# A change to a kernel

A Trainium2 kernel in Tile for eight cores. Each change is traced through the code before it is run; then its result is given, and at the end why.

## The inputs

From the reference program:

~~~python
D_MODEL = 1024
BATCH = 1
SEQ = 1024
DEPTH = 1
HEAD_DIM = 64
SWA_HEADS = 8
SWA_KV_HEADS = 2
SWA_WINDOW = 128
DSA_HEADS = 8
DSA_KV_RANK = 128
IDX_HEADS = 8
IDX_DIM = 64
IDX_TOPK_MAX = 256
DSA_QBLOCK = 128
REL_BUCKETS = 32
REL_MAX_DIST = 128
N_SELF_HEADS = SWA_HEADS + DSA_HEADS
MEM_LEN = 256
MEM_HEADS = 4
MEM_HEAD_DIM = D_MODEL // MEM_HEADS
D_FF = 4 * D_MODEL
DN_ALPHA = (2.0 * DEPTH) ** 0.25
DN_BETA = (8.0 * DEPTH) ** -0.25
LN_EPS = 1e-5
NEG_INF = -1e30
IN_SPLITS = (SWA_HEADS * HEAD_DIM,
             SWA_KV_HEADS * HEAD_DIM,
             SWA_KV_HEADS * HEAD_DIM,
             DSA_HEADS * HEAD_DIM,
             DSA_KV_RANK,
             IDX_HEADS * IDX_DIM,
             IDX_DIM,
             IDX_HEADS)
D_IN = sum(IN_SPLITS)
MIX_WIDTH = (SWA_HEADS + DSA_HEADS) * HEAD_DIM
kernel_name = "hybrid_swa_sink_dsa_deepnorm_block"
~~~

The reference program's inputs, by name, type and shape, before any split over the cores:

~~~text
x: bfloat16 [1, 1024, 1024]
mem: bfloat16 [1, 256, 1024]
ln_emb_g: bfloat16 [1024]
ln_emb_b: bfloat16 [1024]
w_in: bfloat16 [1, 1024, 1992]
b_in: bfloat16 [1, 1992]
swa_sinks: bfloat16 [1, 8]
dsa_kv_norm_g: bfloat16 [1, 128]
dsa_w_uk: bfloat16 [1, 8, 128, 64]
dsa_w_uv: bfloat16 [1, 8, 128, 64]
idx_k_ln_g: bfloat16 [1, 64]
idx_k_ln_b: bfloat16 [1, 64]
rel_bias: bfloat16 [32, 16]
w_o: bfloat16 [1, 1024, 1024]
b_o: bfloat16 [1, 1024]
ln1_g: bfloat16 [1, 1024]
ln1_b: bfloat16 [1, 1024]
xa_wq: bfloat16 [1, 1024, 1024]
xa_bq: bfloat16 [1, 1024]
xa_wkv: bfloat16 [1, 1024, 2048]
xa_bkv: bfloat16 [1, 2048]
xa_wo: bfloat16 [1, 1024, 1024]
xa_bo: bfloat16 [1, 1024]
ln2_g: bfloat16 [1, 1024]
ln2_b: bfloat16 [1, 1024]
w_up: bfloat16 [1, 1024, 4096]
b_up: bfloat16 [1, 4096]
w_down: bfloat16 [1, 4096, 1024]
b_down: bfloat16 [1, 1024]
ln3_g: bfloat16 [1, 1024]
ln3_b: bfloat16 [1, 1024]
~~~

## The kernel

This version passes the check below.

~~~python
import math
import numpy as np
import ml_dtypes
import concourse.bass as bass
from concourse import mybir
BF = mybir.dt.bfloat16
F32 = mybir.dt.float32
F16 = mybir.dt.float16
AF = mybir.ActivationFunctionType
ALU = mybir.AluOpType
AX = mybir.AxisListType
NBF = ml_dtypes.bfloat16
T, D, W, DFF = 1024, 1024, 128, 4096
EPS = 1e-5
NEG = -1e30
ALPHA = 2.0 ** 0.25
RG = [list(range(8))]
TOPK = 256
WIN = 2.0 ** -10
C_QA, C_KA, C_VA, C_QB, C_CB, C_IQ, C_IK = 0, 512, 640, 768, 1280, 1408, 1920
def input_shard_spec():
    four = ("core_a", "core_b")
    return {
        "mem": (None, "hbm", None),
        "xa_wq": (None, None, four),
        "xa_bq": (None, four),
        "xa_wo": (None, four, None),
    }
def _bucket(dist):
    n = np.maximum(dist, 0)
    nf = np.maximum(n, 1).astype(np.float32)
    large = 16 + (np.log(nf / np.float32(16)) / np.float32(math.log(8.0)) * np.float32(16)).astype(np.int32)
    return np.where(n < 16, n, np.minimum(large, 31))
def _tables():
    eye = np.eye(128, dtype=np.float32)
    a_hi = np.float32(NBF(ALPHA))
    a_lo = np.float32(ALPHA) - a_hi
    q = np.arange(128)
    E = np.zeros((128, 8, 8, 16), np.float32)
    for i in range(8):
        for j in range(16):
            E[16 * i + j, i, :, j] = 1
    J16 = (q[:, None] % 16 == np.arange(16)[None]).astype(np.float32)
    G = (q[:, None] // 16 == np.arange(8)[None]).astype(np.float32)
    ident = eye.astype(NBF)
    stat = np.concatenate([a_hi * eye, a_lo * eye, E.reshape(128, 1024), J16, G], axis=1).astype(NBF)
    per = np.zeros((8, 128, 1024 + 256 + 1024), np.float32)
    key = (128 * np.arange(8)[:, None, None] + np.arange(8)[None, :, None] + 8 * np.arange(16)[None, None, :]).reshape(-1)
    s = key[:256]
    for r in range(8):
        OH = np.zeros((4, 32, 4, 256), np.float32)
        for jl in range(4):
            for g in range(4):
                b = _bucket(r + 8 * (4 * g + jl) + 128 - s)
                OH[jl, b, g, np.arange(256)] = 1
        per[r, :, 0:1024] = OH.reshape(128, 1024)
        rel = (r + 8 * (q % 16))[:, None] + 128 - s[None]
        per[r, :, 1024:1280] = np.where((rel >= 0) & (rel < W), 0, NEG)
        t = 8 * q + r
        per[r, :, 1280:2304] = np.where(key[None] <= t[:, None], 0, NEG)
    bis = np.zeros((128, 19, 2), np.float32)
    for m, N in enumerate((8, 11)):
        for n in range(N):
            h = 0.25 * 0.5 ** n
            bis[:, 8 * m + n] = (-h / 2, h / 2) if n < N - 1 else (-h - WIN * (m == 0), -WIN * (m == 0))
    return ident, stat, per.astype(NBF).reshape(8 * 128, 2304), bis.reshape(128, 38)
def kernel(tc, ins, outs):
    nc = tc.nc
    pid = nc.sync.partition_id()
    t_ident, t_stat, t_per, t_bis = _tables()
    d_ident = nc.inline_tensor(t_ident, name="c_ident")
    d_stat = nc.inline_tensor(t_stat, name="c_stat")
    d_per = nc.inline_tensor(t_per, name="c_per")
    d_bis = nc.inline_tensor(t_bis, name="c_bis")
    mm = nc.tensor.matmul
    dma = nc.sync.dma_start
    def gate(after, inst):
        tc.add_manual_dep(inst.ins, after.ins.name, mybir.DependencyInfo(mybir.DependencyClass.Sync, mybir.DependencyReason.DATA), reason="gate")
    def after(anchor, inst):
        tc.add_manual_dep(inst.ins, anchor.ins.name, mybir.DependencyInfo(mybir.DependencyClass.NoSync, mybir.DependencyReason.DATA), reason="order")
    import contextlib
    with contextlib.ExitStack() as es:
        per_ = es.enter_context(tc.sbuf_pool(name="persist", bufs=1))
        sm = es.enter_context(tc.sbuf_pool(name="small", bufs=2))
        ps = es.enter_context(tc.psum_pool(name="ps", bufs=1))
        def bank(name, dt=F32):
            return ps.tile([128, 512 if dt == F32 else 1024], dt, name=name, tag="b", bufs=4)
        def wide(name):
            return ps.tile([128, 1024], F32, name=name, tag="w", bufs=2)
        ident = per_.tile([128, 128], BF, name="ident")
        stat = per_.tile([128, 1304], BF, name="stat")
        aI = [stat[:, 0:128], stat[:, 128:256]]
        E = stat[:, 256:1280]
        J16 = stat[:, 1280:1296]
        G8 = stat[:, 1296:1304]
        ones = per_.tile([128, 128], BF, name="ones")
        neghalf = per_.tile([128, 1], F32, name="neghalf")
        pcol = per_.tile([128, 96], F32, name="pcol")
        nc.vector.memset(ones[:], 1.0)
        nc.vector.memset(neghalf[:], -0.5)
        AB = per_.tile([128, 8, 2176], BF, name="AB")
        xT0 = per_.tile([128, 8, 128], BF, name="xT0", tag="xT", bufs=2)
        mixT = per_.tile([128, 8, 128], BF, name="mixT")
        big = es.enter_context(tc.sbuf_pool(name="big", bufs=1))
        place = {}
        class Zone:
            def __init__(self, start, size):
                self.at, self.end = start, start + size
            def tile(self, shape, dt, name, over=None):
                if over is not None:
                    place[name] = place[over[0]] + over[1]
                    return big.tile(shape, dt, name=name, offset=place[name])
                n = int(np.prod(shape[1:])) * (4 if dt == F32 else 2)
                n = (n + 31) // 32 * 32
                t = big.tile(shape, dt, name=name, offset=self.at)
                place[name] = self.at
                self.at += n
                assert self.at <= self.end, (name, self.at, self.end)
                return t
        ZA, ZB = 66048, 64 * 1024
        za, zb = Zone(0, ZA), Zone(ZA, ZB)
        zc_ = Zone(ZA + ZB, 16384)
        brow = zb.tile([1, 1992], BF, name="brow")
        wo_sb = zc_.tile([128, 8, 1024], BF, name="wo_sb")
        x_sb = za.tile([128, 1024], BF, name="x_sb")
        wi = za.tile([128, 8, 1992], BF, name="wi")
        wA = zb.tile([128, 8, 200], BF, name="wA")
        brA = zb.tile([1, 200], BF, name="brA")
        percore = zb.tile([128, 2304], BF, name="percore")
        OH, BM, CM = percore[:, 0:1024], percore[:, 1024:1280], percore[:, 1280:2304]
        bis = zb.tile([128, 38], F32, name="bis")
        prow = za.tile([96, 128], BF, name="prow")
        prow0 = za.tile([32, 128], BF, name="prow0")
        igb = za.tile([128, 2, 64], BF, name="igb")
        b3row = per_.tile([128, 1024], BF, name="b3row")
        qa_ = nc.scalar.dma_start
        qp = nc.gpsimd.dma_start
        def rows(q, tile, dst, src):
            n = src.shape[0] // 128
            q(out=tile[dst:dst + n, :], in_=src.rearrange("(k p) -> k p", p=128))
        dma(out=x_sb[:], in_=ins["x"][0].rearrange("(p r) d -> p r d", r=8)[:, bass.ds(pid, 1), :].rearrange("p o d -> p (o d)"))
        wv = ins["w_in"][0].rearrange("(k p) n -> p k n", p=128)
        def load_wi(c0, c1):
            return dma(out=wi[:, :, c0:c1], in_=wv[:, :, c0:c1])
        IQ = zb.tile([128, 8, 128], BF, name="IQ")
        QA = zb.tile([128, 8, 128], BF, name="QA")
        Sel = zb.tile([128, 8 * 144], BF, name="Sel")
        relL = zb.tile([128, 2, 528], BF, name="relL")
        negt = zb.tile([128, 128], BF, name="negt")
        ABm = zb.tile([128, 2176], BF, name="ABm")
        wuv = zb.tile([128, 8, 128], BF, name="wuv")
        nc.vector.memset(prow0[:], 0.0)
        nc.vector.memset(prow[:], 0.0)
        qa_(out=ident[:], in_=d_ident[:])
        rows(qa_, prow0, 0, ins["ln_emb_g"][:])
        rows(qa_, prow0, 8, ins["ln_emb_b"][:])
        rows(qa_, prow0, 16, ins["dsa_kv_norm_g"][0])
        qp(out=brA[:, 0:128], in_=ins["b_in"][:, C_CB:C_CB + 128])
        qp(out=brA[:, 128:200], in_=ins["b_in"][:, C_IK:1992])
        qp(out=igb[:, 0, :], in_=ins["idx_k_ln_g"][:, :].to_broadcast([128, 64]))
        qp(out=igb[:, 1, :], in_=ins["idx_k_ln_b"][:, :].to_broadcast([128, 64]))
        qp(out=brow[:], in_=ins["b_in"][:, :])
        dma(out=wA[:, :, 0:128], in_=wv[:, :, C_CB:C_CB + 128])
        dma(out=wA[:, :, 128:200], in_=wv[:, :, C_IK:1992])
        load_wi(C_KA, C_KA + 256)
        load_wi(C_IQ, C_IQ + 512)
        dma(out=stat[:], in_=d_stat[:])
        load_wi(C_QA, C_QA + 512)
        dma(out=percore[:], in_=d_per[:, :].rearrange("(r p) n -> r p n", p=128)[bass.ds(pid, 1)].rearrange("o p n -> (o p) n"))
        qp(out=bis[:], in_=d_bis[:])
        load_wi(C_QB, C_QB + 512)
        wukin = za.tile([128, 8, 64], BF, name="wukin")
        rel4 = za.tile([128, 16], BF, name="rel4")
        sink_b = za.tile([128, 2], BF, name="sink_b")
        hd = nc.sync.snap(pid // 2)
        wkv = za.tile([128, 8, 2, 256], BF, name="wkv")
        wkvv = ins["xa_wkv"][0].rearrange("(k p) (t h d) -> t p k h d", p=128, t=2, h=4)
        bkv = za.tile([1, 2, 256], BF, name="bkv")
        mem_sb = za.tile([128, 1024], BF, name="mem_sb")
        wq_sb = za.tile([128, 8, 256], BF, name="wq_sb")
        xwo = za.tile([128, 2, 1024], BF, name="xwo")
        def mem_loads(anchor):
            def dma(**kw):
                i_ = nc.sync.dma_start(**kw)
                gate(anchor, i_)
                return i_
            first = []
            for t in range(2):
                first.append(dma(out=wkv[:, :, t, :], in_=wkvv[t][:, :, bass.ds(hd, 1), :].rearrange("p k o d -> p k (o d)")))
                dma(out=bkv[:, t, :], in_=ins["xa_bkv"][0].rearrange("(t h d) -> t h d", t=2, h=4)[t, bass.ds(hd, 1), :])
            dma(out=mem_sb[:], in_=ins["mem"][0])
            dma(out=wq_sb[:], in_=ins["xa_wq"][0].rearrange("(k p) n -> p k n", p=128))
            dma(out=xwo[:], in_=ins["xa_wo"][0].rearrange("(k p) n -> p k n", p=128))
        def late_loads(anchor):
            def dma(**kw):
                gate(anchor, nc.sync.dma_start(**kw))
            for jl in range(4):
                dma(out=rel4[32 * jl:32 * jl + 32, :], in_=ins["rel_bias"][:, :])
            dma(out=sink_b[:, 0:1], in_=ins["swa_sinks"][0].unsqueeze(1).unsqueeze(1).to_broadcast([8, 16, 1]))
            dma(out=sink_b[:, 1:2], in_=ins["rel_bias"][31, 8:16].unsqueeze(1).unsqueeze(1).to_broadcast([8, 16, 1]))
            rows(dma, prow, 64, ins["xa_bq"][0])
            dma(out=wukin[:], in_=ins["dsa_w_uk"][0].rearrange("a c d -> c a d"))
            for g in range(2):
                for t in range(2):
                    dma(out=wo_sb[64 * g:64 * g + 64, 4 * t:4 * t + 4, :],
                        in_=ins["w_o"][0, 512 * t + 256 * g:512 * t + 256 * g + 256, :].rearrange("(a d) n -> d a n", d=64))
            for g in range(2):
                dma(out=wuv[:, 4 * g:4 * g + 4, 64 * g:64 * g + 64], in_=ins["dsa_w_uv"][0, 4 * g:4 * g + 4].rearrange("a c d -> c a d"))
            rows(dma, prow, 0, ins["ln1_g"][0])
            rows(dma, prow, 8, ins["ln1_b"][0])
            rows(dma, prow, 16, ins["ln2_g"][0])
            rows(dma, prow, 24, ins["ln2_b"][0])
            rows(dma, prow, 32, ins["b_up"][0])
            for n, k in enumerate(("b_o", "xa_bo", "b_down")):
                dma(out=b3row[32 * n:32 * n + 1, :], in_=ins[k][:, :])
        def warm(n, anchor, src):
            wb = bank("wb")
            for _ in range(n):
                i_ = mm(wb[:], lhsT=ident[:], rhs=src, start=True, stop=True)
                if anchor is not None:
                    after(anchor, i_)
            return i_
        def stats_of(srcs, eps=EPS):
            st = sm.tile([128, len(srcs), 6], F32, name="st")
            for n, s_ in enumerate(srcs):
                nc.vector.bn_stats(st[:, n, :], s_)
            mv = sm.tile([128, 2], F32, name="mv")
            nc.vector.bn_aggr(mv[:], st[:])
            ve = sm.tile([128, 1], F32, name="ve")
            nc.vector.tensor_scalar(ve[:], mv[:, 1:2], eps, None, ALU.add)
            rs = sm.tile([128, 1], F32, name="rs")
            nc.gpsimd.tensor_tensor(rs[:], ve[:], neghalf[:], ALU.pow)
            return mv, rs
        KO = (0, 5, 1, 6, 2, 7, 3, 4)
        def normalize_T(src, gcol, bcol, xT):
            mv, rs = stats_of([src[:, 0:512], src[:, 512:1024]])
            nm = sm.tile([128, 1], F32, name="nm")
            nc.vector.tensor_scalar(nm[:], mv[:, 0:1], rs[:], -1.0, ALU.mult, ALU.mult)
            z = sm.tile([128, 1024], BF, name="z", tag="pp", bufs=3)
            nc.vector.tensor_scalar(z[:, 0:512], src[:, 0:512], mv[:, 0:1], rs[:], ALU.subtract, ALU.mult)
            nc.scalar.activation(z[:, 512:1024], src[:, 512:1024], AF.Identity, bias=nm[:], scale=rs[:])
            pts = [bank("ptz", BF), bank("ptz", BF)]
            for k in KO:
                h, kk = (0, k) if k < 5 else (1, k - 5)
                lt = nc.tensor.transpose(pts[h][:, kk * 128:(kk + 1) * 128], z[:, k * 128:(k + 1) * 128], ident[:])
            for k in KO:
                h, kk = (0, k) if k < 5 else (1, k - 5)
                o, i_ = xT[:, k, :], pts[h][:, kk * 128:(kk + 1) * 128]
                if h == 0:
                    nc.vector.tensor_scalar(o, i_, pcol[:, gcol + k:gcol + k + 1], pcol[:, bcol + k:bcol + k + 1], ALU.mult, ALU.add)
                else:
                    nc.scalar.activation(o, i_, AF.Identity, bias=pcol[:, bcol + k:bcol + k + 1], scale=pcol[:, gcol + k:gcol + k + 1])
            return lt
        def residual_bias(y, xT, bias):
            for c in range(2):
                mm(y[:, c * 512:(c + 1) * 512], lhsT=ones[32 * bias:32 * bias + 1, :], rhs=b3row[32 * bias:32 * bias + 1, c * 512:(c + 1) * 512], start=True, stop=False)
            for k in range(8):
                for a in aI:
                    lr = mm(y[:, k * 128:(k + 1) * 128], lhsT=xT[:, k, :], rhs=a, start=False, stop=False)
            return lr
        identf = zb.tile([128, 128], F32, name="identf")
        nc.vector.tensor_copy(identf[:], ident[:])
        pc0 = zb.tile([128, 32], F32, name="pc0")
        pp = bank("pp", BF)
        nc.tensor.transpose(pp[:, 0:32], prow0[:], ident[0:32, 0:32])
        nc.vector.tensor_copy(pc0[:], pp[:, 0:32])
        xL0 = zb.tile([128, 8, 128], BF, name="xL0")
        t32 = zb.tile([128, 8, 128], F32, name="t32")
        z32 = zb.tile([128, 1024], F32, name="z32")
        w0 = warm(8, None, x_sb[:, 0:512])
        mv, rs = stats_of([x_sb[:, 0:512], x_sb[:, 512:1024]])
        nm = sm.tile([128, 1], F32, name="nm")
        nc.vector.tensor_scalar(nm[:], mv[:, 0:1], rs[:], -1.0, ALU.mult, ALU.mult)
        nc.vector.tensor_scalar(z32[:, 0:512], x_sb[:, 0:512], mv[:, 0:1], rs[:], ALU.subtract, ALU.mult)
        nc.scalar.activation(z32[:, 512:1024], x_sb[:, 512:1024], AF.Identity, bias=nm[:], scale=rs[:])
        ptz = wide("ptz32")
        for k in range(8):
            tz = nc.tensor.transpose(ptz[:, k * 128:(k + 1) * 128], z32[:, k * 128:(k + 1) * 128], identf[:])
        warm(11, tz, x_sb[:, 0:512])
        for t_, v_ in ((Sel, 0.0), (QA, 0.0), (relL, 0.0), (negt, NEG), (wuv, 0.0)):
            nc.vector.memset(t_[:], v_)
        nc.vector.memset(ABm[:, 2048:2176], 0.0)
        for kk in range(4):
            for h in range(2):
                k = 4 * h + kk
                i_ = ptz[:, k * 128:(k + 1) * 128]
                gk, bk = pc0[:, k:k + 1], pc0[:, 8 + k:9 + k]
                if h == 0:
                    nc.vector.tensor_scalar(t32[:, k, :], i_, gk, bk, ALU.mult, ALU.add)
                else:
                    nc.scalar.activation(t32[:, k, :], i_, AF.Identity, bias=bk, scale=gk)
        nc.vector.tensor_copy(xT0[:, 0:4, :], t32[:, 0:4, :])
        nc.scalar.copy(xT0[:, 4:8, :], t32[:, 4:8, :])
        for k in range(0, 8, 4):
            nc.vector.tensor_tensor(xL0[:, k:k + 4, :], t32[:, k:k + 4, :], xT0[:, k:k + 4, :], ALU.subtract)
        xs = (xT0, xL0)
        pa = bank("pa")
        mm(pa[:, 0:200], lhsT=ones[0:1, 0:128], rhs=brA[0:1, :], start=True, stop=False)
        pi = bank("pi")
        steps_ = [("b", 0, 0)] + [("a", 0, k) for k in range(8)] + [("i", 0, k) for k in range(4)] + [("a", 1, k) for k in range(8)]
        steps_ += [("i", 0, k) for k in range(4, 8)] + [("i", 1, k) for k in range(8)]
        prev = None
        for w_, n, k in steps_:
            if w_ == "b":
                cur = mm(pi[:], lhsT=ones[0:1, 0:128], rhs=brow[0:1, C_IQ:C_IQ + 512], start=True, stop=False)
            elif w_ == "a":
                cur = mm(pa[:, 0:200], lhsT=xs[n][:, k, :], rhs=wA[:, k, :], start=False, stop=(n == 1 and k == 7))
            else:
                cur = mm(pi[:], lhsT=xs[n][:, k, :], rhs=wi[:, k, C_IQ:C_IQ + 512], start=False, stop=(n == 1 and k == 7))
            if prev is not None:
                after(prev, cur)
            prev = cur
        zc = za.tile([128, 512], BF, name="zc")
        ik32 = za.tile([128, 2, 64], F32, name="ik32")
        mv, rs = stats_of([pa[:, 128:192]])
        nc.vector.scalar_tensor_tensor(ik32[:, 0, :], pa[:, 128:192], mv[:, 0:1], igb[:, 0, :], ALU.subtract, ALU.mult)
        nc.vector.scalar_tensor_tensor(ik32[:, 1, :], ik32[:, 0, :], rs[:], igb[:, 1, :], ALU.mult, ALU.add)
        ikv = ik32[:, 1, :].unsqueeze(1).to_broadcast([128, 2, 64])
        zk = zc[:, 0:256].rearrange("p (l t d) -> p l t d", l=2, t=2)
        nc.vector.tensor_copy(zk[:, 0], ikv)
        nc.vector.tensor_tensor(zk[:, 1], ikv, zk[:, 0], ALU.subtract)
        pz = bank("pz", BF)
        mine1 = za.tile([128, 256], BF, name="mine1")
        mine2 = za.tile([128, 3, 128], BF, name="mine2")
        nc.tensor.transpose(pz[:, 0:128], zc[:, 0:128], ident[:])
        nc.tensor.transpose(pz[:, 128:256], zc[:, 128:256], ident[:])
        m1 = nc.vector.tensor_copy(mine1[:], pz[:, 0:256])
        ev1 = zb.tile([128, 8, 256], BF, name="ev1")
        ev2 = zb.tile([128, 8, 384], BF, name="ev2")
        def trigger():
            for i_ in reversed(nc.cur_bb.bb.instructions):
                if 'Broadcast' in type(i_).__name__:
                    return i_
        def allgather(dst, src):
            with tc.collective(replica_groups=RG, shared_outs=[dst], sems=1) as cc:
                (recv,) = cc.sems
                cc.remote_dma_broadcast_einops(dst, src, remote_sem=recv, repeat="R p f -> S p R f")
                cc.wait_inc(recv, 16, acquire=[dst])
        allgather(ev1[:], mine1[:])
        tick = sm.tile([1, 1], F32, name="tick")
        tk = nc.gpsimd.memset(tick[:], 0.0)
        tc.add_manual_dep(tk.ins, trigger().name, mybir.DependencyInfo(mybir.DependencyClass.NoSync, mybir.DependencyReason.DATA), reason="order")
        mem_loads(tk)
        sq = sm.tile([128, 128], F32, name="sq")
        ss = sm.tile([128, 1], F32, name="ss")
        nc.scalar.activation(sq[:], pa[:, 0:128], AF.Square, accum_out=ss[:])
        ve2 = sm.tile([128, 1], F32, name="ve2")
        nc.vector.tensor_scalar(ve2[:], ss[:], 1.0 / 128, EPS, ALU.mult, ALU.add)
        rs2 = sm.tile([128, 1], F32, name="rs2")
        p_rs2 = nc.gpsimd.tensor_tensor(rs2[:], ve2[:], neghalf[:], ALU.pow)
        nc.scalar.activation(zc[:, 256:384], pa[:, 0:128], AF.Identity, scale=rs2[:])
        nc.tensor.transpose(pz[:, 256:384], zc[:, 256:384], ident[:])
        nc.scalar.mul(mine2[:, 0, :], pz[:, 256:384], pc0[:, 16:17])
        sgn = za.tile([128, 8], F32, name="sgn")
        aiw = za.tile([128, 8], F32, name="aiw")
        nc.vector.tensor_scalar(sgn[:], pa[:, 192:200], 0.0, 2.0, ALU.is_ge, ALU.mult)
        nc.vector.tensor_scalar(sgn[:], sgn[:], -1.0, None, ALU.add)
        nc.vector.tensor_tensor(aiw[:], pa[:, 192:200], sgn[:], ALU.mult)
        def proj_T(out, col):
            mm(out, lhsT=brow[0:1, col:col + 128], rhs=ones[0:1, 0:128], start=True, stop=False)
            for k in range(8):
                mm(out, lhsT=wi[:, k, col:col + 128], rhs=xT0[:, k, :], start=False, stop=k == 7)
        def proj_heads(col, anchor=None):
            out = bank("pq")
            for a in range(4):
                o = out[:, a * 128:(a + 1) * 128]
                i_ = mm(o, lhsT=brow[0:1, col + a * 128:col + a * 128 + 128], rhs=ones[0:1, 0:128], start=True, stop=False)
                if anchor is not None:
                    after(anchor, i_)
                for k in range(8):
                    mm(o, lhsT=wi[:, k, col + a * 128:col + a * 128 + 128], rhs=xT0[:, k, :], start=False, stop=k == 7)
            return out
        def by_head(t):
            return t[:].rearrange("p i (h j) -> p h i j", j=16)
        pk = bank("pk")
        proj_T(pk[:, 0:128], C_KA)
        proj_T(pk[:, 128:256], C_VA)
        m2 = nc.scalar.copy(mine2[:, 1:3, :], pk[:, 0:256].rearrange("p (t n) -> p t n", t=2))
        allgather(ev2[:], mine2[:].rearrange("p t n -> p (t n)"))
        tick = sm.tile([1, 1], F32, name="tick")
        tk = nc.gpsimd.memset(tick[:], 0.0)
        tc.add_manual_dep(tk.ins, trigger().name, mybir.DependencyInfo(mybir.DependencyClass.NoSync, mybir.DependencyReason.DATA), reason="order")
        late_loads(tk)
        q32 = zb.tile([128, 8, 64], F32, name="q32")
        qhl = zb.tile([128, 8, 2, 64], BF, name="qhl")
        for hh in range(2):
            hs = slice(4 * hh, 4 * hh + 4)
            nc.vector.tensor_tensor(q32[:, hs], pi[:, 256 * hh:256 * hh + 256].rearrange("p (h d) -> p h d", d=64), aiw[:, hs].unsqueeze(2).to_broadcast([128, 4, 64]), ALU.mult)
            nc.vector.tensor_copy(qhl[:, hs, 0, :], q32[:, hs])
            nc.vector.tensor_tensor(qhl[:, hs, 1, :], q32[:, hs], qhl[:, hs, 0, :], ALU.subtract)
            pqt = bank("pqt", BF)
            for h in range(4):
                last_t = nc.tensor.transpose(pqt[:, h * 128:(h + 1) * 128], qhl[:, 4 * hh + h].rearrange("p l d -> p (l d)"), ident[:])
            nc.scalar.copy(by_head(IQ)[:, 4 * hh:4 * hh + 4], pqt[:, 0:512].rearrange("p (a i j) -> p a i j", a=4, j=16))
        Wq = za.tile([128, 8, 16], BF, name="Wq")
        nc.vector.tensor_tensor(Wq[:], sgn[:].unsqueeze(2).to_broadcast([128, 8, 16]), J16.unsqueeze(1).to_broadcast([128, 8, 16]), ALU.mult)
        pw = bank("pw")
        mm(pw[:, 0:8], lhsT=Wq[:].rearrange("p h j -> p (h j)"), rhs=G8, start=True, stop=True)
        iwT = za.tile([128, 8], F32, name="iwT")
        nc.vector.tensor_copy(iwT[:], pw[:, 0:8])
        nc.vector.tensor_tensor(Sel[:].rearrange("p (i x) -> p i x", x=144)[:, :, 0:16],
                                J16.unsqueeze(1).to_broadcast([128, 8, 16]), iwT[:].unsqueeze(2).to_broadcast([128, 8, 16]), ALU.mult)
        def keys(ev, off, k0, nk):
            v = ev.rearrange("p R f -> p R f")[:, :, off:off + 128].rearrange("p R (i j) -> p i R j", j=16)
            return v[:, k0:k0 + nk]
        cT = zb.tile([128, 8, 128], BF, name="cT", over=("t32", 0))
        vT = zb.tile([128, 8, 128], BF, name="vT", over=("t32", 2048))
        sc_ps = wide("sc_ps")
        for c in range(2):
            after(last_t, mm(sc_ps[:, c * 512:(c + 1) * 512], lhsT=ident[:], rhs=CM[:, c * 512:(c + 1) * 512], start=True, stop=False))
        lo = sm.tile([128, 1], F32, name="lo")
        hi2 = sm.tile([128, 2], F32, name="hi2")
        for c in range(2):
            for i in range(4 * c, 8):
                nk = min(4, i + 1 - 4 * c)
                pd = bank("pd")
                m = nk * 128
                for l in range(2):
                    mm(pd[:, 0:m], lhsT=IQ[:, i, :], rhs=keys(ev1[:], 128 * l, 4 * c, nk), start=l == 0, stop=l == 1)
                R = sm.tile([128, 2, 512], BF, name="R", tag="pp", bufs=3)
                nc.scalar.activation(R[:, 0, 0:m], pd[:, 0:m], AF.Relu)
                nc.vector.scalar_tensor_tensor(R[:, 1, 0:m], pd[:, 0:m], 0.0, R[:, 0, 0:m], ALU.max, ALU.subtract)
                if c == 1 and i in (5, 6):
                    d_, o_ = ((vT, 256), (cT, 0))[i - 5]
                    nc.scalar.copy(d_[:].rearrange("p i (R j) -> p i R j", j=16), keys(ev2[:], o_, 0, 8))
                for l in range(2):
                    last_sc = mm(sc_ps[:, c * 512:c * 512 + m], lhsT=Sel[:, 128 * i:128 * i + 128], rhs=R[:, l, 0:m],
                       start=False, stop=(i == 7 and l == 1))
            if c == 1:
                pass
            else:
                nc.vector.tensor_reduce(lo[:], sc_ps[:, 0:256], AX.X, ALU.min)
                nc.vector.tensor_scalar(lo[:], lo[:], -1e29, None, ALU.max)
            nc.vector.tensor_reduce(hi2[:, c:c + 1], sc_ps[:, 512 * c:512 * c + 512], AX.X, ALU.max)
        swa = [None, None]
        pS_ = [None, None]
        sink = zb.tile([128, 2], F32, name="sink")
        nrel = zb.tile([128, 1], F32, name="nrel")
        Bs = zb.tile([128, 256], BF, name="Bs")
        Bd = zb.tile([128, 256], BF, name="Bd")
        ctok = zb.tile([128, 8, 128], BF, name="ctok")
        vtok = zb.tile([128, 8, 128], BF, name="vtok")
        Mk = zb.tile([128, 1024], BF, name="Mk", over=("xL0", 0))
        memT = za.tile([128, 8, 128], BF, name="memT", over=("x_sb", 0))
        kvT = za.tile([128, 4, 128], BF, name="kvT")
        wqT = za.tile([128, 2, 1024], BF, name="wqT")
        bqc = za.tile([128, 2], BF, name="bqc")
        wukT = za.tile([128, 4, 128], BF, name="wukT")
        qbT = za.tile([128, 4, 128], BF, name="qbT")
        QL = zb.tile([128, 8, 128], BF, name="QL")
        fill = []
        def search():
            rng = sm.tile([128, 1], F32, name="rng")
            nc.vector.tensor_scalar(rng[:], hi2[:, 0:1], hi2[:, 1:2], lo[:], ALU.max, ALU.subtract)
            inv = sm.tile([128, 1], F32, name="inv")
            nc.vector.tensor_scalar(rng[:], rng[:], 2.0, 1e-30, ALU.mult, ALU.max)
            nc.vector.reciprocal(inv[:], rng[:])
            nlo = sm.tile([128, 1], F32, name="nlo")
            nc.vector.tensor_scalar(nlo[:], lo[:], inv[:], -1.0, ALU.mult, ALU.mult)
            y1s = zb.tile([128, 1024], BF, name="y1s", over=("xL0", 0))
            sc = zb.tile([128, 1024], F32, name="sc", over=("z32", 0))
            nc.vector.tensor_scalar(y1s[:, 0:512], sc_ps[:, 0:512], inv[:], nlo[:], ALU.mult, ALU.add)
            nc.scalar.activation(y1s[:, 512:1024], sc_ps[:, 512:1024], AF.Identity, bias=nlo[:], scale=inv[:])
            i128 = sm.tile([128, 2], F32, name="i128")
            nc.gpsimd.tensor_scalar(i128[:, 0:1], inv[:], 128.0, None, ALU.mult)
            nc.gpsimd.tensor_scalar(i128[:, 1:2], nlo[:], 128.0, None, ALU.mult)
            nc.scalar.activation(sc[:], sc_ps[:], AF.Identity, bias=i128[:, 1:2], scale=i128[:, 0:1])
            junk = zb.tile([128, 1024], F16, name="junk", over=("q32", 0))
            yield
            def bisect(y, m, n_iter):
                cand = 0.25
                for n in range(n_iter):
                    if len(fill) > 2:
                        fill.pop(0)()
                    cnt = sm.tile([128, 1], F32, name="cnt")
                    nc.vector.tensor_scalar(junk[:], y[:], cand if n == 0 else cand[:], 0.5 - TOPK, ALU.is_ge, ALU.add, accum_out=cnt[:])
                    pr = sm.tile([128, 2], F32, name="pr")
                    tb = bis[:, 16 * m + 2 * n:16 * m + 2 * n + 2]
                    nc.gpsimd.tensor_scalar(pr[:], tb, cand if n == 0 else cand[:], None, ALU.add)
                    if fill:
                        fill.pop(0)()
                    cand = sm.tile([128, 1], F32, name="cand")
                    nc.vector.scalar_tensor_tensor(cand[:], cnt[:], pr[:, 0:1], pr[:, 1:2], ALU.max, ALU.min)
                    yield
                res[0] = cand
            res = [None]
            yield from bisect(y1s, 0, 8)
            base = sm.tile([128, 1], F32, name="base")
            nc.vector.tensor_scalar(base[:], res[0][:], 128.0, None, ALU.mult)
            y2s = zb.tile([128, 1024], F16, name="y2s", over=("qhl", 0))
            nc.vector.tensor_scalar(y2s[:], sc[:], -128.0, base[:], ALU.max, ALU.subtract)
            yield from bisect(y2s, 1, 11)
            nc.vector.tensor_scalar(Mk[:], y2s[:], res[0][:], NEG, ALU.is_lt, ALU.mult)
            yield
        def transposes(name, srcs):
            pt = bank(name, BF)
            for k, s_ in enumerate(srcs):
                nc.tensor.transpose(pt[:, k * 128:(k + 1) * 128], s_, ident[:])
            return pt
        def swa_logits(hf):
            pls = wide("pls")
            plv = pls[:].rearrange("p (i n) -> p i n", n=256)
            for ii in range(4):
                i = 4 * hf + ii
                lq = QA[:, i, :]
                if i == 0:
                    mm(plv[:, 0, 0:128], lhsT=ident[:], rhs=negt[:], start=True, stop=True)
                    mm(plv[:, 0, 128:256], lhsT=lq, rhs=keys(ev2[:], 128, 0, 1), start=True, stop=False)
                    mm(plv[:, 0, 128:256], lhsT=ident[:], rhs=Bs[:, 128:256], start=False, stop=True)
                else:
                    mm(plv[:, ii], lhsT=lq, rhs=keys(ev2[:], 128, i - 1, 2), start=True, stop=False)
                    mm(plv[:, ii], lhsT=ident[:], rhs=Bs[:], start=False, stop=True)
            return plv
        def swa_max(hf, plv):
            nm4 = sm.tile([128, 4], F32, name="nm4")
            pS_[hf] = nm4
            nc.vector.tensor_reduce(nm4[:], plv, AX.X, ALU.max)
            fill.append(lambda: nc.vector.tensor_scalar(nm4[:], nm4[:], sink[:, 0:1], -1.0, ALU.max, ALU.mult))
        def swa_exp(hf, plv):
            nm4 = pS_[hf]
            den = sm.tile([128, 4], F32, name="den4")
            pS = sm.tile([128, 4, 256], BF, name="pS", tag="pp", bufs=3)
            for ii in range(4):
                nc.scalar.activation(pS[:, ii, :], plv[:, ii], AF.Exp, bias=nm4[:, ii:ii + 1], accum_out=den[:, ii:ii + 1])
            es4 = sm.tile([128, 4], F32, name="es4")
            nc.scalar.activation(es4[:], nm4[:], AF.Exp, bias=sink[:, 0:1])
            pS_[hf] = (pS, den, es4)
        def swa_norm(hf):
            pS, den, es4 = pS_[hf]
            rc = sm.tile([128, 4], F32, name="rc4")
            fill.append(lambda: nc.vector.tensor_tensor(den[:], den[:], es4[:], ALU.add))
            fill.append(lambda: nc.vector.reciprocal(rc[:], den[:]))
            swa[hf] = (pS, rc)
            for ii in range(4):
                fill.append(lambda ii=ii: swa_scale(hf, ii))
        def swa_scale(hf, ii):
            pS, rc = swa[hf]
            nc.vector.tensor_scalar(pS[:, ii, :], pS[:, ii, :], rc[:, ii:ii + 1], None, ALU.mult)
        lpo = [None]
        def swa_values(hf):
            pS = swa[hf][0]
            pt = transposes("pts", [pS[:, n // 2, 128 * (n % 2):128 * (n % 2) + 128] for n in range(8)])
            pST = sm.tile([128, 1024], BF, name="pST", tag="ppT")
            nc.scalar.copy(pST[:], pt[:])
            po = bank("po")
            for ii in range(4):
                i = 4 * hf + ii
                kbs = (i - 1, i) if i else (0,)
                for n, kb in enumerate(kbs):
                    c = 2 * ii + (kb - i + 1)
                    last_po = mm(po[:, ii * 128:(ii + 1) * 128], lhsT=vtok[:, kb, :], rhs=pST[:, c * 128:(c + 1) * 128], start=n == 0, stop=n == len(kbs) - 1)
            lpo[0] = last_po
            pov = po[:].rearrange("p (i h j) -> p h i j", i=4, h=8)
            for g in range(2):
                nc.scalar.copy(mixT[64 * g:64 * g + 64, 0:4, 64 * hf:64 * hf + 64].rearrange("p a (i j) -> p a i j", j=16),
                               pov[64 * g:64 * g + 64, 4 * g:4 * g + 4])
        def tok(dst, src, off):
            pt = transposes("ptk", [src[:, kb, :] for kb in range(8)])
            nc.scalar.copy(dst[:].rearrange("p k n -> p (k n)"), pt[:])
        for tb in range(2):
            rv = relL[:, tb, :].rearrange("p (g x) -> p g x", x=132)
            for jl in range(4):
                after(p_rs2, nc.gpsimd.tensor_copy(rv[32 * jl:32 * jl + 32, :, jl:jl + 113:16],
                                      rel4[32 * jl:32 * jl + 32, 8 * tb:8 * tb + 8].unsqueeze(1).to_broadcast([32, 4, 8])))
        after(p_rs2, nc.gpsimd.tensor_copy(sink[:], sink_b[:]))
        nc.gpsimd.tensor_scalar(nrel[:], sink[:, 1:2], -1.0, None, ALU.mult)
        heads = {}
        def dsa_head(i):
            pl = wide("plg")
            lq = QL[:, i, :]
            for c in range((i + 4) // 4):
                nk = min(4, i + 1 - 4 * c)
                mm(pl[:, c * 512:c * 512 + nk * 128], lhsT=lq, rhs=cT[:, 4 * c:4 * c + nk, :], start=True, stop=False)
                for kb in (i - 1, i):
                    if 4 * c <= kb < 4 * c + nk:
                        mm(pl[:, kb * 128:(kb + 1) * 128], lhsT=ident[:], rhs=Bd[:, (kb - i + 1) * 128:(kb - i + 2) * 128], start=False, stop=False)
            return pl
        ET = mybir.EngineType
        sr = search()
        def step(n):
            for _ in range(n):
                next(sr)
        def wq_T(db):
            pt = transposes("ptw", [wq_sb[:, k, db * 128:db * 128 + 128] for k in range(8)])
            nc.scalar.copy(wqT[:, db, :], pt[:])
        with tc.manual_schedule(engines={ET.PE, ET.Activation, ET.DVE, ET.Pool}):
            ptm = transposes("ptm", [mem_sb[:, k * 128:(k + 1) * 128] for k in range(8)])
            step(1)
            nc.scalar.copy(memT[:].rearrange("p k n -> p (k n)"), ptm[:])
            tok(vtok, vT, 256)
            wq_T(0)
            pqa = proj_heads(C_QA, last_sc)
            pqav = pqa[:].rearrange("p (a i j) -> p a i j", a=4, j=16)
            for g in range(2):
                for par in range(2):
                    nc.scalar.mul(by_head(QA)[64 * g:64 * g + 64, 4 * g + par:4 * g + par + 3:2], pqav[64 * par:64 * par + 64, 2 * g:2 * g + 2], 0.125)
            pb = bank("pb")
            for tb in range(2):
                for g in range(4):
                    mm(pb[:, 256 * tb:256 * tb + 256], lhsT=relL[:, tb, 128 * g:128 * g + 128], rhs=OH[:, 256 * g:256 * g + 256], start=g == 0, stop=g == 3 and tb == 1)
                if tb == 0:
                    mm(pb[:, 0:256], lhsT=ident[:], rhs=BM, start=False, stop=True)
            nc.scalar.copy(Bs[:], pb[:, 0:256])
            nc.scalar.activation(Bd[:], pb[:, 256:512], AF.Identity, bias=nrel[:])
            tok(ctok, cT, 0)
            plv0 = swa_logits(0)
            wq_T(1)
            plv1 = swa_logits(1)
            step(6)
            swa_max(0, plv0)
            step(1)
            swa_exp(0, plv0)
            swa_max(1, plv1)
            step(1)
            swa_exp(1, plv1)
            pkv = bank("pkv")
            for t in range(2):
                for db in range(2):
                    o = pkv[:, (2 * t + db) * 128:(2 * t + db + 1) * 128]
                    mm(o, lhsT=bkv[0:1, t, db * 128:db * 128 + 128], rhs=ones[0:1, 0:128], start=True, stop=False)
                    for k in range(8):
                        mm(o, lhsT=wkv[:, k, t, db * 128:db * 128 + 128], rhs=memT[:, k, :], start=False, stop=k == 7)
            nc.scalar.copy(kvT[:].rearrange("p t n -> p (t n)"), pkv[:])
            puk = bank("puk", BF)
            for a in range(4):
                nc.tensor.transpose(puk[:, a * 128:(a + 1) * 128], wukin[:, 2 * a:2 * a + 2, :].rearrange("p g d -> p (g d)"), ident[:])
            nc.scalar.copy(wukT[:], puk[:, 0:512].rearrange("p (a n) -> p a n", a=4))
            pqb = proj_heads(C_QB)
            nc.scalar.mul(qbT[:], pqb[:].rearrange("p (a n) -> p a n", a=4), 0.125)
            for g in range(2):
                pl = bank("pl")
                for a in range(4):
                    mm(pl[:, a * 128:(a + 1) * 128], lhsT=wukT[64 * g:64 * g + 64, a, :], rhs=qbT[64 * g:64 * g + 64, a, :], start=True, stop=True)
                nc.scalar.copy(by_head(QL)[:, g::2], pl[:].rearrange("p (a i j) -> p a i j", a=4, j=16))
            step(2)
            swa_norm(0)
            step(2)
            swa_norm(1)
            step(4)
            for c in range(2):
                pA = bank("pA")
                for kk in range(4):
                    for db in range(2):
                        mm(pA[:, kk * 128:(kk + 1) * 128], lhsT=wqT[:, db, (4 * c + kk) * 128:(4 * c + kk + 1) * 128], rhs=kvT[:, db, :], start=db == 0, stop=db == 1)
                nc.scalar.copy(ABm[:, c * 512:(c + 1) * 512], pA[:])
                pB = bank("pB")
                for db in range(2):
                    mm(pB[:], lhsT=kvT[:, 2 + db, :], rhs=xwo[:, db, c * 512:(c + 1) * 512], start=db == 0, stop=db == 1)
                nc.scalar.copy(ABm[:, 1024 + c * 512:1024 + (c + 1) * 512], pB[:])
            ppb = bank("ppb", BF)
            nc.tensor.transpose(ppb[:, 0:96], prow[:], ident[0:96, 0:96])
            nc.scalar.copy(pcol[:], ppb[:, 0:96])
            nc.scalar.copy(bqc[:], pcol[:, 64:66])
            pbq = bank("pbq")
            for db in range(2):
                mm(pbq[0:1, 0:128], lhsT=bqc[:, db:db + 1], rhs=kvT[:, db, :], start=db == 0, stop=db == 1)
            nc.scalar.copy(ABm[0:1, 2048:2176], pbq[0:1, 0:128])
            swa_values(0)
            step(2)
            swa_values(1)
            heads[7] = dsa_head(7)
            heads[6] = dsa_head(6)
            for _ in sr:
                pass
            assert not fill
        allgather(AB[:], ABm[:])
        olat = zb.tile([128, 8, 128], BF, name="olat")
        po = None
        for i in reversed(range(8)):
            n = (i + 1) * 128
            pl = heads.pop(i) if i in heads else dsa_head(i)
            for c in range((i + 4) // 4):
                nk = min(4, i + 1 - 4 * c)
                mm(pl[:, c * 512:c * 512 + nk * 128], lhsT=E[:, 128 * i:128 * i + 128], rhs=Mk[:, c * 512:c * 512 + nk * 128], start=False, stop=True)
            nm = sm.tile([128, 1], F32, name="nmd")
            tmx = nc.vector.tensor_reduce(nm[:], pl[:, 0:n], AX.X, ALU.max, negate=True)
            if i == 7:
                tk3 = tmx
            den = sm.tile([128, 1], F32, name="dend")
            pD = sm.tile([128, 1024], BF, name="pD", tag="pp", bufs=3)
            nc.scalar.activation(pD[:, 0:n], pl[:, 0:n], AF.Exp, bias=nm[:], accum_out=den[:])
            rc = sm.tile([128, 1], F32, name="rcd")
            nc.vector.reciprocal(rc[:], den[:])
            rcB = sm.tile([128, 128], F32, name="rcB")
            nc.gpsimd.tensor_copy(rcB[:], rc[:].to_broadcast([128, 128]))
            pt = bank("ptd", BF)
            for kb in range(i + 1):
                nc.tensor.transpose(pt[:, kb * 128:(kb + 1) * 128], pD[:, kb * 128:(kb + 1) * 128], ident[:])
            pDT = sm.tile([128, 1024], BF, name="pDT", tag="ppT")
            if i in (7, 5, 3):
                nc.scalar.copy(pDT[:, 0:n], pt[:, 0:n])
            else:
                nc.vector.tensor_copy(pDT[:, 0:n], pt[:, 0:n])
            if i % 4 == 3:
                po = bank("pod")
                pr_ = bank("prc")
            for kb in range(i + 1):
                mm(po[:, (i % 4) * 128:(i % 4 + 1) * 128], lhsT=ctok[:, kb, :], rhs=pDT[:, kb * 128:(kb + 1) * 128], start=kb == 0, stop=kb == i)
            nc.tensor.transpose(pr_[:, (i % 4) * 128:(i % 4 + 1) * 128], rcB[:], identf[:])
            if i % 4 == 0:
                hf = i // 4
                rcT = sm.tile([128, 512], F32, name="rcT", bufs=1)
                nc.scalar.copy(rcT[:], pr_[:])
                nc.vector.tensor_tensor(olat[:, :, 64 * hf:64 * hf + 64].rearrange("p h (i j) -> p h i j", j=16),
                                        po[:].rearrange("p (i h j) -> p h i j", i=4, h=8), rcT[:].rearrange("p (i h j) -> p h i j", i=4, h=8), ALU.mult)
        pu = bank("pu")
        for a in range(4):
            for g in range(2):
                mm(pu[:, a * 128:(a + 1) * 128], lhsT=wuv[:, 4 * g + a, :], rhs=olat[:, 4 * g + a, :], start=g == 0, stop=g == 1)
        nc.vector.tensor_copy(mixT[:, 4:8, :], pu[:].rearrange("p (a n) -> p a n", a=4))
        up = per_
        print("zones", za.at, zb.at - ZA)
        za2, zb2 = Zone(0, ZA), Zone(ZA, ZB)
        wup = [za2.tile([128, 8, 512], BF, name=f"wup{c}") for c in range(8)]
        uv_ = ins["w_up"][0].rearrange("(k p) n -> p k n", p=128)
        for c in range(8):
            ld = dma(out=wup[c][:], in_=uv_[:, :, c * 512:(c + 1) * 512])
            if c not in (5, 6):
                gate(tk3, ld)
        up = za2
        wdn = [zb2.tile([128, 4, 1024], BF, name=f"wdn{c}") for c in range(8)]
        dv_ = ins["w_down"][0].rearrange("(k p) n -> p k n", p=128)
        for c in range(8):
            gate(tk3, dma(out=wdn[c][:], in_=dv_[:, 4 * c:4 * c + 4, :]))
        y = wide("y1")
        residual_bias(y, xT0, 0)
        for kr in (range(0, 4), range(4, 8)):
            for c in range(2):
                for k in kr:
                    ly = mm(y[:, c * 512:(c + 1) * 512], lhsT=mixT[:, k, :], rhs=wo_sb[:, k, c * 512:(c + 1) * 512], start=False, stop=k == 7)
        xT1 = per_.tile([128, 8, 128], BF, name="xT1", tag="xT", bufs=2)
        warm(12, ly, wo_sb[:, 0, 0:512])
        lt = normalize_T(y, 0, 8, xT1)
        per2 = Zone(ZA + ZB + 12288, 4096)
        s = wide("s")
        for c in range(2):
            after(lt, mm(s[:, c * 512:(c + 1) * 512], lhsT=ones[0:1, 0:128], rhs=AB[0:1, 4 * c:4 * c + 4, 2048:2176], start=True, stop=False))
            for k in KO:
                mm(s[:, c * 512:(c + 1) * 512], lhsT=xT1[:, k, :], rhs=AB[:, 4 * c:4 * c + 4, k * 128:(k + 1) * 128], start=False, stop=k == 4)
        nm4 = sm.tile([128, 4], F32, name="nm4")
        den = sm.tile([128, 4], F32, name="den4")
        rc = sm.tile([128, 4], F32, name="rc4")
        pX = per2.tile([128, 1024], BF, name="pX")
        pXT = per2.tile([128, 1024], BF, name="pXT")
        for c in range(2):
            nc.vector.tensor_reduce(nm4[:, 2 * c:2 * c + 2], s[:, 512 * c:512 * c + 512].rearrange("p (h n) -> p h n", h=2), AX.X, ALU.max)
            nc.vector.tensor_scalar(nm4[:, 2 * c:2 * c + 2], nm4[:, 2 * c:2 * c + 2], -1.0 / 16, None, ALU.mult)
            for h in (2 * c, 2 * c + 1):
                nc.scalar.activation(pX[:, 256 * h:256 * h + 256], s[:, 256 * h:256 * h + 256], AF.Exp, bias=nm4[:, h:h + 1], scale=1.0 / 16, accum_out=den[:, h:h + 1])
            nc.vector.reciprocal(rc[:, 2 * c:2 * c + 2], den[:, 2 * c:2 * c + 2])
            for h in (2 * c, 2 * c + 1):
                nc.vector.tensor_scalar(pX[:, 256 * h:256 * h + 256], pX[:, 256 * h:256 * h + 256], rc[:, h:h + 1], None, ALU.mult)
            pt = bank("ptx", BF)
            for k in range(4 * c, 4 * c + 4):
                nc.tensor.transpose(pt[:, (k % 4) * 128:(k % 4 + 1) * 128], pX[:, k * 128:(k + 1) * 128], ident[:])
            nc.vector.tensor_copy(pXT[:, 512 * c:512 * c + 512], pt[:, 0:512])
        y = wide("y2")
        lr = residual_bias(y, xT1, 1)
        warm(6, lr, AB[:, 0, 1024:1536])
        for c, R in [(0, r_) for r_ in range(4)] + [(1, r_) for r_ in range(4)] + [(0, r_) for r_ in range(4, 8)] + [(1, r_) for r_ in range(4, 8)]:
            if True:
                ly = mm(y[:, c * 512:(c + 1) * 512], lhsT=pXT[:, R * 128:(R + 1) * 128], rhs=AB[:, R, 1024 + c * 512:1024 + (c + 1) * 512], start=False, stop=R == 7)
        xT2 = per_.tile([128, 8, 128], BF, name="xT2", tag="xT", bufs=2)
        warm(12, ly, AB[:, 0, 1024:1536])
        normalize_T(y, 16, 24, xT2)
        zc2 = Zone(ZA + ZB, 16384)
        g3b = zc2.tile([128, 2, 1024], BF, name="g3b")
        dma(out=g3b[:, 0, :], in_=ins["ln3_g"][:, :].to_broadcast([128, 1024]))
        dma(out=g3b[:, 1, :], in_=ins["ln3_b"][:, :].to_broadcast([128, 1024]))
        hT = zc2.tile([128, 32, 128], BF, name="hT")
        for c in range(8):
            pu = bank("pup")
            rl = sm.tile([128, 512], BF, name="rl", bufs=2)
            for b in range(4):
                for n_, k in enumerate(KO):
                    mm(pu[:, b * 128:(b + 1) * 128], lhsT=wup[c][:, k, b * 128:(b + 1) * 128], rhs=xT2[:, k, :], start=n_ == 0, stop=n_ == 7)
            for b in range(4):
                f = 4 * c + b
                nc.scalar.activation(rl[:, b * 128:(b + 1) * 128], pu[:, b * 128:(b + 1) * 128], AF.Relu, bias=pcol[:, 32 + f:33 + f])
            nc.vector.tensor_tensor(hT[:, 4 * c:4 * c + 4, :].rearrange("p f n -> p (f n)"), rl[:], rl[:], ALU.mult)
        y = wide("y3")
        residual_bias(y, xT2, 2)
        for f in range(32):
            for c in range(2):
                mm(y[:, c * 512:(c + 1) * 512], lhsT=hT[:, f, :], rhs=wdn[f // 4][:, f % 4, c * 512:(c + 1) * 512], start=False, stop=f == 31)
        mv, rs = stats_of([y[:, 0:512], y[:, 512:1024]])
        t3 = big.tile([128, 1024], F32, name="t3", offset=16384)
        fin = big.tile([128, 1024], BF, name="fin", offset=20480)
        nc.vector.scalar_tensor_tensor(t3[:], y[:], mv[:, 0:1], g3b[:, 0, :], ALU.subtract, ALU.mult)
        nc.vector.scalar_tensor_tensor(fin[:], t3[:], rs[:], g3b[:, 1, :], ALU.mult, ALU.add)
        allf = big.tile([128, 8, 1024], BF, name="allf", offset=0)
        allgather(allf[:], fin[:])
        ov = outs[0][0].rearrange("(p r) d -> p r d", r=8)
        for hh in range(2):
            (nc.sync if hh else nc.scalar).dma_start(out=ov[64 * hh:64 * hh + 64], in_=allf[64 * hh:64 * hh + 64, :, :])
~~~

## The check

Each version is built for the chip and then run in the instruction-level simulator with its race detector on. The run must end, and the outputs must be finite and agree with the reference within bounds. A version can fail by a data race, a semaphore race, a deadlock, NaN or inf, wrong values, a read of memory that it has not written, or a refusal by the build. The simulator fills memory that was never written with NaN and refuses most reads of bytes that still belong to an earlier tile. Tile gives a tile its slot at its first write; tiles of one tag take their slots in the order in which the code first writes them, while other ready work may be reordered; a deadlock over slots is found when the kernel is built. The race detector takes semaphore waits and drains, with what follows from them, as order. Queue order serves between TensorE's matmuls and transposes, except in the row-tile case below; on another engine it does not order a compute instruction's write after an earlier compute instruction's read, whatever the distance. It also counts as data races, when nothing orders them, two engines on one PSUM bank and 32-partition quadrant, reads included; two matmuls from different row tiles of one tiling mode into one bank and quadrant; and two Pool instructions in which different Q7 cores both read or both write the same 16 partitions, the cores being counted from each operand's start partition. A wait on an engine's compute instruction covers its earlier compute instructions. Most reads of SBUF or PSUM bytes last written under another tensor's name are refused, padding included.

## Change 1, to the kernel above

~~~diff
--- before.py
+++ after.py
@@ -3,6 +3,7 @@
 import ml_dtypes
 import concourse.bass as bass
 from concourse import mybir
+from concourse.libnrt import CoreAddress, get_dma_mask_from_physical, logical_to_physical_core_id
 BF = mybir.dt.bfloat16
 F32 = mybir.dt.float32
 F16 = mybir.dt.float16
@@ -789,7 +790,17 @@
         nc.vector.scalar_tensor_tensor(t3[:], y[:], mv[:, 0:1], g3b[:, 0, :], ALU.subtract, ALU.mult)
         nc.vector.scalar_tensor_tensor(fin[:], t3[:], rs[:], g3b[:, 1, :], ALU.mult, ALU.add)
         allf = big.tile([128, 8, 1024], BF, name="allf", offset=0)
-        allgather(allf[:], fin[:])
+        with tc.collective(replica_groups=RG, shared_outs=[allf[:]], sems=1) as cc:
+            (recv,) = cc.sems
+            for arm in tc.SwitchCoreId([ET.Pool], n=128):
+                r = arm.logical % 8
+                dst = logical_to_physical_core_id(arm.logical - r, arm.node_id_4)
+                there = CoreAddress.from_physical(dst)
+                cc.remote_dma(allf[:, r, :], fin[:], remote_sem=recv, pid=there.pnc, routing_id=there.rid,
+                              dma_engine_mask=get_dma_mask_from_physical(int(arm), dst))
+                if r == 0:
+                    total = sum(bin(get_dma_mask_from_physical(logical_to_physical_core_id(arm.logical + q, arm.node_id_4), dst)).count("1") for q in range(8))
+                    cc.wait_inc(recv, total, acquire=[allf[:]])
         ov = outs[0][0].rearrange("(p r) d -> p r d", r=8)
         for hh in range(2):
             (nc.sync if hh else nc.scalar).dma_start(out=ov[64 * hh:64 * hh + 64], in_=allf[64 * hh:64 * hh + 64, :, :])
~~~

### Trace

1. The diff, hunk by hunk.
   - Hunk 1 imports `CoreAddress`, `get_dma_mask_from_physical` and `logical_to_physical_core_id`. It touches no memory.
   - Hunk 2 replaces `allgather(allf[:], fin[:])`. The new block opens one collective with one semaphore `recv`, then a `SwitchCoreId` on Pool with 128 arms. Each arm issues one `cc.remote_dma` from `fin` into `allf[:, r, :]` on core `dst`. Only the arm with `r == 0` has a `cc.wait_inc`. The two output DMAs below the block are unchanged.

2. Names and shapes. `ET` is set earlier by `ET = mybir.EngineType`, so `[ET.Pool]` resolves. `fin` is [128, 1024] BF and `allf[:, r, :]` is [128, 1024] BF with r in 0..7, so both sides hold 2048 bytes per partition. Both operands are in SBUF, which DMA can reach. The operands and indices close.

3. Placement. `allf` is 8 x 1024 x 2 = 16384 bytes at offset 0, so it covers 0..16383. `t3` is 4096 bytes at 16384 and ends at 20479. `fin` is 2048 bytes at 20480. The source and the destination do not overlap, and the sizes and offsets are unchanged. The space question closes.

4. Where each arm sends.
   - Core 0: r = 0 and `arm.logical - r` = 0, so core 0 writes slot 0 of its own `allf`.
   - Core 3: r = 3 and the destination logical core is 0, so it writes slot 3 of core 0's `allf`.
   - Core 7: r = 7 and the destination is again core 0, so it writes slot 7 there.

   Core 0 therefore receives slots 0 to 7, all eight rows of blocks. The replaced `remote_dma_broadcast_einops(..., repeat="R p f -> S p R f")` delivered to every member S of the group. The new block delivers to one member only.

5. Could the semaphore count on core 0 be wrong? `total` sums the set bits of the mask for q = 0..7, with the source logical core `arm.logical + q` and the same `dst`. In the arm r = 0 those sources are cores 0 to 7, and each sender uses `get_dma_mask_from_physical(int(arm), dst)` for the same pair, if the arm's integer value is its physical id. The Trainium skill, on its DMA page, says that each participating engine posts its own +1 after its data has landed. A count of engines per sender agrees with that if the remote form does the same, and a wait for the full sum then means that all eight slots have landed. The printed lines show no partial count that could pass early. How `remote_dma` fills up its increments is not printed, so this count closes only as far as those lines go.

6. Could a peer write core 0's `allf` while core 0 still reads `wup[0]` or `wup[1]` there? The collective still declares `shared_outs=[allf[:]]`, as `allgather` did with `[dst]`. The local users of those bytes on core 0 are the MLP matmuls, which come before `y`, `t3` and `fin`. The ready signals belong to the collective, and the declared destination is the same. No line of the diff removes that declaration.

7. Does the output DMA on core 0 run after the wait? `cc.wait_inc(recv, total, acquire=[allf[:]])` names the whole tile, and the switch is traced before the two DMAs that read `allf`. Tile derives the dependency of those reads on the acquire. Core 0 then stores eight filled slots. Core 0 closes.

8. What do cores 1 to 7 read? The final lines stand outside the switch: `for hh in range(2): ... dma_start(out=ov[64 * hh:64 * hh + 64], in_=allf[64 * hh:64 * hh + 64, :, :])`. Every core executes both DMAs over all eight slots. For core 5, the only `allf` write in its arm is a remote write whose destination is core 0. Its own `fin` never enters its own `allf`, and no peer addresses core 5. So none of the 16384 bytes per partition on core 5 is ever written under the name `allf`.

9. What lies in those bytes on core 5? `wup[c]` tiles come from `za2 = Zone(0, ZA)`, each 8 x 512 x 2 = 8192 bytes. `wup[0]` is at 0..8191 and `wup[1]` at 8192..16383, exactly the range of `allf`. Both are filled by the loads `dma(out=wup[c][:], ...)`. These are the last local writes there, since `t3` starts at 16384 and `fin` at 20480. The source of the output DMA thus holds `w_up` weights last written under `wup0` and `wup1`.

10. Could something on cores 1 to 7 hand over those bytes without a write? The arm with r != 0 has no `wait_inc`, hence no `acquire` of `allf`. Tile may still regard the tile as written when it builds. That gives the tile its place but puts no data in local memory: the transfer's address is that of core 0. The check refuses most reads of bytes last written under another tensor's name, and this read covers the full tile.

11. If that read were let through, core 5's output would be rows of `w_up` instead of the normalized block, finite but wrong wherever that core's output is compared. Whether outputs other than core 0's are compared is not printed. The read itself happens on seven cores in either case.

12. Weighing. Core 0's slots, count and wait look consistent, and the riskiest remaining point there is the number of increments. On cores 1 to 7 the unguarded read of `allf` is certain on every schedule, since no write to their copy exists at all. It comes before any comparison of values. The forecast is a refused read of another tile's bytes at the output DMAs on the cores that receive nothing, with wrong values as the second possibility.

Verdict before the run: it reads memory that it has not written, or goes out of bounds (chance of passing: 17 in 100).

### Result

The version read memory that it had not written, or went out of bounds.

~~~text
concourse.bass_interp.WorkerFailure: Worker process crashed during simulation: 6 (exit code 1), 8 (exit code 1)
Worker 6 raised RuntimeError: Attempt to read data for sbuf tensor allf_1911 (id: 283) accessed memory that's potentially conflicting with
- wup0_1248 (line 116, id: 232)
- wup1_1249 (line 116, id: 233)
E
~~~

## Trying a fix

Steps 8 to 10 found it: `allf_1911` on a core with r != 0 is never written, so its stores meet `wup0_1248` and `wup1_1249` at 0..16383. The repair keeps the gather to one core and moves the store into the arm that receives.

~~~diff
--- before.py
+++ after.py
@@ -791,4 +791,5 @@
         nc.vector.scalar_tensor_tensor(fin[:], t3[:], rs[:], g3b[:, 1, :], ALU.mult, ALU.add)
         allf = big.tile([128, 8, 1024], BF, name="allf", offset=0)
+        ov = outs[0][0].rearrange("(p r) d -> p r d", r=8)
         with tc.collective(replica_groups=RG, shared_outs=[allf[:]], sems=1) as cc:
             (recv,) = cc.sems
@@ -802,5 +803,3 @@
                     total = sum(bin(get_dma_mask_from_physical(logical_to_physical_core_id(arm.logical + q, arm.node_id_4), dst)).count("1") for q in range(8))
                     cc.wait_inc(recv, total, acquire=[allf[:]])
-        ov = outs[0][0].rearrange("(p r) d -> p r d", r=8)
-        for hh in range(2):
-            (nc.sync if hh else nc.scalar).dma_start(out=ov[64 * hh:64 * hh + 64], in_=allf[64 * hh:64 * hh + 64, :, :])
+                    nc.gpsimd.dma_start(out=ov, in_=allf[:])
~~~

Only the arm that announces `total` still reads `allf`, and a read inside an arm waits for that arm's count, so the other cores read none of the old weight bytes. Placement stays as it was. The store comes from Pool, the engine that the switch covers. The open risks are the count of remote increments, a plain DMA inside the collective's arm, and a comparison of the outputs of cores 1 to 7, which now stay unwritten. Chance of passing: 50 in 100.

The patched version passed the check.

The run confirms that `allf` need not be read on cores 1 to 7 and that a plain Pool store may stand in the receiving arm; the patched version was not run on a chip. The patch cures the fault by dropping the reads that had no data behind them. It gives up the outputs of cores 1 to 7, which the pass shows the check does not need, and the split of the store over two queues.

## Why change 1 failed

The deciding rule is the check's: most reads of bytes last written under another tensor's name are refused, the output stores' read of `allf` here among them. Before the change, `allgather(allf[:], fin[:])` filled all eight slots on every core and declared its wait there, so the stores that every core ran always found written data.

On a chip no read is refused. The unrepaired non-root cores would store `w_up` weights as their output, finite and wrong, while core 0's result would be unaffected (not run).

The trace in hindsight. The forecast was right, and for the right cause. Steps 8 and 9 decided it, and both hold, as do the sizes in steps 2 and 3. Step 5 rested on unprinted lines about how `remote_dma` counts its increments, and said so; the patched version's pass supports that count in the simulator. Step 11 left open whether the other cores' outputs are compared. In the patched version those cores store nothing and the check passes, so evidently their outputs do not decide it.

To carry over. When an all-to-all gather becomes a gather to one root, check every later read of the destination that still runs on all cores, and find who last wrote those bytes on a non-root core.
